# A change to a kernel

A Trainium2 kernel in raw Bass. Each change is traced through the code before it is run; then its result is given, and at the end why.

## The inputs

From the reference program:

~~~python
D_MODEL = 1024
BATCH = 1
SEQ = 512
DEPTH = 2
N_MEM = 256
HEAD_DIM = 64
ROPE_DIM = HEAD_DIM // 4
ROPE_THETA = 500000.0
RMS_EPS = 1e-6
N_TOK_HEADS = 12
N_MEM_HEADS = 4
MIX_WIDTH = (N_TOK_HEADS + N_MEM_HEADS) * HEAD_DIM
MEM_Q = N_MEM_HEADS * HEAD_DIM
D_FF = ((8 * D_MODEL // 3 + 255) // 256) * 256
Q_BLOCK = 128
DSA_KV_RANK = 128
DSA_NOPE = HEAD_DIM - ROPE_DIM
IDX_HEADS = 8
IDX_DIM = 64
DSA_TOPK_MAX = 256
DSA_COLS = [N_TOK_HEADS * HEAD_DIM, DSA_KV_RANK, ROPE_DIM,
            IDX_HEADS * IDX_DIM, IDX_DIM, IDX_HEADS, MEM_Q]
NSA_GROUPS = 2
NSA_HPG = N_TOK_HEADS // NSA_GROUPS
CMP_LEN = 32
CMP_STRIDE = 16
CMP_HIDDEN = 128
SLC_LEN = 64
SLC_TOP_MAX = 16
WIN = 512
NSA_Q_BLOCK = 64
FORCE_SCORE = 1e9
NSA_KV = NSA_GROUPS * HEAD_DIM
NSA_COLS = [N_TOK_HEADS * HEAD_DIM, NSA_KV, NSA_KV, NSA_KV, NSA_KV, NSA_KV, NSA_KV,
            N_TOK_HEADS * 3, MEM_Q]
N_A = (DEPTH + 1) // 2
N_B = DEPTH // 2
N_MIXERS = 2
N_GLA_LAYERS = (DEPTH + 1) // 2
def setup_inputs(seed=0):
    out = dict(first_inputs(seed))
    for name, value in second_inputs(seed + 1).items():
        if name != "x":
            out[name + "_2"] = value
    return out
def setup_inputs(seed=0):
    import zlib
    import numpy as np
    out = dict(_drawn_inputs(seed))
    spreads = {}
    factors = {'mem_norm': 8.0,
     'dsa_ckv_norm': 4.453,
     'nsa_cmp_pos_k': 64.0,
     'gla_b_gate_up_2': 8.0,
     'swa_sinks_2': 8.0,
     'ffn_norm': 3.913,
     'nsa_cmp_pos_v': 5.606,
     'nsa_cmp_k_w1': 4.038,
     'nsa_cmp_k_w2': 3.84}
    for name, (base, spread) in spreads.items():
        noise = np.random.default_rng([zlib.crc32(name.encode()), seed]).standard_normal(out[name].shape)
        drawn = base * np.exp(spread * noise) if base else spread * noise
        out[name] = __import__('jax').numpy.asarray(drawn.astype(out[name].dtype))
    for name, factor in factors.items():
        out[name] = (out[name] * factor).astype(out[name].dtype)
    return out
~~~

## The kernel

This version passes the check below. Parts that the changes do not touch are left out, as marked.

~~~python
import math
from contextlib import ExitStack
import numpy as np
import concourse.bass as bass
from concourse import mybir
F32 = mybir.dt.float32
F32R = mybir.dt.float32r
BF16 = mybir.dt.bfloat16
I32 = mybir.dt.int32
ALU = mybir.AluOpType
ACT = mybir.ActivationFunctionType
AX = mybir.AxisListType
P = 128
SEQ, D, N_MEM, DEPTH = 512, 1024, 256, 2
KT = D // P
TT = SEQ // P
HD, ROPE = 64, 16
TOK_HEADS, MEM_HEADS = 12, 4
RANK, IDX_HEADS, IDX_DIM, TOPK = 128, 8, 64, 128
# ... lines 20 to 24 left out
GLA_HEADS, GLA_CHUNK = 4, 64
N_CHUNK = SEQ // GLA_CHUNK
# ... lines 27 to 31 left out
RING = 4
RAW = 2
AHEAD = RING - 1
GAINS = ["attn0", "attn1", "ffn0", "ffn1", "final", "mem0", "mem1", "mixpre0", "mixpre1", "mixpost0",
# ... lines 36 to 45 stand in the diff
    jobs += [("widx", 1), ("dsa_k", 1), ("dsa_v", 0), ("rope.dsa_k", 0)]
    jobs += [(f"q0.{j}", 1) for j in range(6)] + [(f"rope.q0.{j}", 0) for j in range(6)]
    jobs += [(f"qmem0.{j}", 1) for j in range(2)]
    for l in range(DEPTH):
        if l == 1:
# ... lines 51 to 54 left out
            jobs += [(f"rope.ks{g}", 0) for g in range(2)] + [(f"rope.kw{g}", 0) for g in range(2)]
            jobs += [("cmp_k", 0), ("cmp_v", 0)]
# ... lines 57 to 63 stand in the diff
        jobs += [(f"sum.ffn{l}", 0)]
        jobs += [(f"up{l}.{j}", 1) for j in range(2 * FT)]
        jobs += [(f"down{l}.{j}", 3) for j in range(KT)]
        jobs += [("sum.attn1" if l == 0 else "sum.final", 0)]
# ... lines 68 to 74 stand in the diff
        jobs += [(f"gds{h}.{n}", 0) for n in range(N_CHUNK - 1)]
        jobs += [(f"go{h}.{j}", 0) for j in range(2)] + [(f"gosum{h}", 0)]
    for l in range(DEPTH):
# ... lines 78 to 81 left out
        jobs += [(f"sum.mixpost{l}", 0), (f"sum.mlppre{l}", 0)]
        for half in range(2):
# ... lines 84 to 90 stand in the diff
for _n, (_name, _c) in enumerate(JOBS):
    JOB[_name], CHUNK[_name], SMALL[_name] = _n, _chunks, _small
# ... lines 93 to 100 stand in the diff
STAGED = {"dsa": 0, "mem0": 12, "nsa0": 16, "nsa1": 22, "mem1": 28, "swa0": 32, "swa1": 40}
PER_PAIR = {n: 18 if n.startswith("nsa") else 8 for n, _ in UNITS}
STREAMS = [[("dsa", 6, 0), ("mem0", 1, 0), ("mem0", 1, 1)],
# ... lines 104 to 136 left out
def program(nc, A):
    with ExitStack() as ctx:
        def sb(name, shape, dt=F32, where=ctx):
            return where.enter_context(nc.sbuf_tensor(name, shape, dt))
        def sem(name):
            return ctx.enter_context(nc.semaphore(name))
        x = sb("x", [P, KT, SEQ])
        h_hi = sb("h_hi", [P, KT, SEQ], F32R)
        h_lo = sb("h_lo", [P, KT, SEQ], F32R)
# ... lines 146 to 153 stand in the diff
        ident = sb("ident", [P, P])
        perm = sb("perm", [P, P])
# ... lines 156 to 160 left out
        ones = sb("ones", [P, P])
        eps = sb("eps", [P, 1])
# ... lines 163 to 168 left out
        v_mem = sb("v_mem", [P, DEPTH, 2, 2 * P])
        nmax = sb("nmax", [P, 9])
# ... lines 171 to 178 stand in the diff
            mem_lo = [sb(f"mem_lo{l}", [P, KT, N_MEM], F32R, s) for l in range(DEPTH)]
        with ExitStack() as s:
            q_dsa = sb("q_dsa", [P, TOK_HEADS, SEQ], F32R, s)
            k_dsa = [sb(f"k_dsa_{part}", [P, SEQ], F32R, s) for part in ("hi", "lo")]
            dsa_v = sb("dsa_v", [P, TT, HD], where=s)
            dsa_mask = sb("dsa_mask", [P, TT, SEQ], BF16, s)
            qmem0 = sb("qmem0", [P, 2, SEQ], where=s)
            with ExitStack() as s2:
                q0 = sb("q0", [P, 6, SEQ], where=s2)
                ckv = sb("ckv", [P, SEQ], where=s2)
                ckv_n = sb("ckv_n", [P, SEQ], where=s2)
# ... lines 190 to 201 left out
            act_lo = sb("act_lo", [P, FT, SEQ], F32R, s)
        with ExitStack() as s:
# ... lines 204 to 211 stand in the diff
            c_max = sb("c_max", [P, TT, 1], where=s)
            c_shift = sb("c_shift", [P, TT, 32], where=s)
# ... lines 214 to 232 left out
            gv = sb("gv", [P, TT, D], where=s)
            gsilu = sb("gsilu", [P, KT, SEQ], where=s)
            glr = sb("glr", [P, SEQ], where=s)
# ... lines 236 to 241 left out
            g_o = sb("g_o", [P, 2, SEQ], where=s)
# ... lines 243 to 255 left out
            k_swa = [sb(f"k_swa_{part}", [P, 2, SEQ], F32R, s) for part in ("hi", "lo")]
# ... lines 257 to 267 left out
        consts_in, mem_in, x_in = sem("consts_in"), sem("mem_in"), sem("x_in")
        cmp_in, gla_in, swa_in = sem("cmp_in"), sem("gla_in"), sem("swa_in")
        raw_loaded = [sem(f"raw_loaded{b}") for b in range(RAW)]
        hi_ready, lo_ready = sem("hi_ready"), sem("lo_ready")
        chunks_used = sem("chunks_used")
        small_done = sem("small_done")
# ... lines 274 to 280 stand in the diff
        idx_ready, idx_relu, idx_added, idx_chain = sem("idx_ready"), sem("idx_relu"), sem("idx_added"), sem("idx_chain")
        dsa_masked = sem("dsa_masked")
        q_staged, pos0_staged = sem("q_staged"), sem("pos0_staged")
        q_rounded, q_split, k_rounded, k_split = sem("q_rounded"), sem("q_split"), sem("k_rounded"), sem("k_split")
        scores_ready, max_ready, probs_ready = sem("scores_ready"), sem("max_ready"), sem("probs_ready")
# ... lines 286 to 296 left out
        dve_step, act_step = sem("dve_step"), sem("act_step")
        relu_done, stored = sem("relu_done"), sem("stored")
        def col(name, k=0):
            n = GAINS.index(name) * KT + k if name in GAINS else len(GAINS) * KT + EXTRA.index(name)
            return cols[:, n:n + 1]
# ... lines 302 to 304 left out
        def wait_product(eng, name, later=0):
            chunks = dict(JOBS)[name]
            if chunks:
                eng.wait_ge(chunks_used, CHUNK[name] + chunks + later)
            else:
                eng.wait_ge(small_done, SMALL[name] + 1)
        def of(name):
            return bank[JOB[name] % 2]
# ... lines 313 to 358 left out
        def _(pool):
# ... lines 360 to 363 left out
            def rests(t, end):
                while t < end and t % RING:
                    rest(t)
                    t += 1
                loops = (end - t) // RING
                if loops:
                    with pool.Fori(0, loops) as i:
                        for u in range(RING):
                            rest(t + u, RING, i)
                for t in range(t + loops * RING, end):
                    rest(t)
            def stage(hh, kind, pair, u, i):
# ... lines 376 to 383 left out
                if kind.startswith("nsa"):
                    src = q1[rows, bass.ds(i + 3 * int(kind[3]), 1), :].rearrange("p a n -> p (a n)")
                    nc.gpsimd.tensor_copy(q_pos0[rows, :], src).then_inc(pos0_staged, 1)
                    pool.wait_ge(pos0_staged, 6 * int(kind[3]) + hh + 1 + 2 * i)
                q, head, _ = split_queries(kind)
                src = q[:, bass.ds(head + hh + 2 * i, 1), :].rearrange("p a n -> p (a n)")
# ... lines 390 to 393 left out
            def pair_of_heads(per, at):
                for hh in range(2):
                    if at(per):
# ... lines 397 to 405 stand in the diff
                if last:
# ... lines 407 to 412 stand in the diff
            def bank_free(n, per=0, i=0):
                if per or n >= 2:
                    pe.wait_ge(evacuated[n % 2], n // 2 + per // 2 * i)
            def chunk_ready(t, per=0, i=0):
                pe.wait_ge(lo_ready, t + 1 + per * i)
            def three(out, w, xs, first, last, swap=False):
                (wh, wl), (xh, xl) = w, xs
                for n, (a, b) in enumerate(((wh, xh), (wh, xl), (wl, xh))):
                    if swap:
                        a, b = b, a
                    r = nc.tensor.matmul(out, a, b, start=first and n == 0, stop=last and n == 2)
                return r
            def slot(t, k, width=P):
                return (w_hi[:, t % RING, k * P:k * P + width], w_lo[:, t % RING, k * P:k * P + width])
            def column_tile(name, hs=(h_hi, h_lo), n=SEQ, last=True, norm=None):
# ... lines 428 to 430 left out
                for k in range(KT):
                    if norm:
                        normed(norm, k)
# ... lines 434 to 439 stand in the diff
                chunk_ready(t)
                for a in range(tiles):
                    out = of(name)[:, a * width:(a + 1) * width]
                    for k in range(KT):
                        xs = (hs[0][:, k, a * P:(a + 1) * P], hs[1][:, k, a * P:(a + 1) * P])
                        r = three(out, slot(t, k, width), xs, k == 0, bias is None and k == KT - 1, swap=True)
                    if bias is not None:
# ... lines 447 to 458 stand in the diff
                wait_evacuated(pe, name)
                nc.tensor.matmul(of(job)[:, :], perm[:, :], rope_tile(name)[0], start=True, stop=True).then_inc(small_done, 1)
# ... lines 461 to 468 left out
            def scores(kind, pair, u, i):
                hh, qt, br = attention_unit(kind, u)
# ... lines 471 to 509 left out
            def values(kind, pair, u, i):
# ... lines 511 to 520 left out
                for n, kt in enumerate(kts):
                    if kind == "dsa":
                        v = dsa_v[:, kt, :]
                    elif kind.startswith("mem"):
                        v = v_mem[:, l, kt, (2 * pair + hh) * HD:(2 * pair + hh + 1) * HD]
# ... lines 526 to 532 stand in the diff
                for u in range(4):
# ... lines 534 to 563 left out
            def down(prefix, hi, lo, tiles, per_tile, step):
                n0, t0 = JOB[f"{prefix}.0"], CHUNK[f"{prefix}.0"]
                with pe.Fori(0, KT // step) as i:
                    for j in range(step):
                        bank_free(n0 + j, step, i)
                        for c in range(per_tile):
# ... lines 570 to 575 left out
                            r.then_inc(chunks_used, 1)
            pe.sem_inc(transposed, 2)
            pe.sem_inc(pv_done, 2)
            pe.wait_ge(consts_made, 1)
            sum_squares("mem", N_MEM)
# ... lines 581 to 593 stand in the diff
            rope("kidx")
# ... lines 595 to 625 left out
            for l in range(DEPTH):
                if l == 1:
                    for s_ in ("kc", "vc", "ks", "kw"):
                        for g in range(2):
                            column_tile(f"{s_}{g}", norm="attn1" if f"{s_}{g}" == "kc0" else None)
# ... lines 631 to 643 left out
                    nc.tensor.matmul(of("cmp_k")[:, 0:2 * N_CMP], cmp_w2k[:, :], cmp_hk[:, :], start=True, stop=True).then_inc(small_done, 1)
# ... lines 645 to 647 left out
                        r = nc.tensor.matmul(of("cmp_v")[:, g * HD:(g + 1) * HD], cmp_hv[:, g, :, :].rearrange("p a c -> p (a c)"),
                                             cmp_w2v[:, :], start=True, stop=True)
                    r.then_inc(small_done, 1)
                    column_tile("q1.0")
# ... lines 652 to 665 stand in the diff
                    pe.wait_ge(q_split, 24)
# ... lines 667 to 679 left out
            column_tile("glr", norm="mixpre0")
# ... lines 681 to 685 left out
            for h in range(4):
# ... lines 687 to 694 stand in the diff
                name = f"gket{h}"
                bank_free(JOB[name])
# ... lines 697 to 715 left out
                for j in range(2):
                    name = f"go{h}.{j}"
                    bank_free(JOB[name])
                    for a in range(TT):
                        c0 = h * 2 * P + j * P
                        r = nc.tensor.matmul(of(name)[:, a * P:(a + 1) * P], gv[:, a, c0:c0 + P], attT[:, a, :], start=True, stop=False)
                        for n in (2 * a, 2 * a + 1):
                            if n:
# ... lines 724 to 735 stand in the diff
                    sum_squares("mixpre1")
                    for g in range(2):
                        column_tile(f"sk{g}", norm=None if g else "mixpre1")
# ... lines 739 to 760 left out
        def _(act):
# ... lines 762 to 771 left out
            def product(name, c=None):
                n = dict(JOBS)[name]
                if n:
                    split_ahead(CHUNK[name] + n - 1)
                wait_product(act, name)
            def move(name, out, src=None, func=ACT.Copy, **how):
                product(name)
                nc.scalar.activation(out, of(name)[:, 0:SEQ] if src is None else src, func, **how).then_inc(evacuated[JOB[name] % 2], 1)
            def square(k, name, src, n=SEQ, ready=None, later=0):
# ... lines 781 to 794 stand in the diff
                    n = (qt - 1) * IDX_HEADS + h
# ... lines 796 to 802 left out
            def exponentials(kind, pair, u, i):
                _, qt, br = attention_unit(kind, u)
# ... lines 805 to 905 left out
            for k in range(KT):
                square(k, "attn0", x[:, k, :])
# ... lines 908 to 923 stand in the diff
            move("widx", widx[:, :, :], of("widx")[:, 0:TT * IDX_HEADS].rearrange("p (a n) -> p a n", a=TT),
                 scale=IDX_HEADS ** -0.5 * IDX_DIM ** -0.5)
# ... lines 926 to 942 left out
            for l in range(DEPTH):
                if l == 1:
# ... lines 945 to 968 left out
                    for n in range(4):
                        act.wait_ge(roped, 13 + n)
                        nc.scalar.activation(k_nsa[0][:, n, :], k_raw[:, n, :], ACT.Copy).then_inc(k_rounded, 1)
# ... lines 972 to 974 left out
                    for j in range(6):
# ... lines 976 to 984 stand in the diff
                        move(f"qmem1.{j}", qmem1[:, j, :], scale=SCALE)
                    attention_stream(act, STREAMS[1], attention_begin, pair_of_heads)
# ... lines 987 to 1008 left out
            for h in range(4):
# ... lines 1010 to 1012 left out
                nc.scalar.activation(g_ab[:, :], of(f"gz{h}")[:, :], ACT.Abs, bias=col(f"gla_b{h}")).then_inc(g_absed, 1)
                act.wait_ge(g_absed, h + 1)
# ... lines 1015 to 1030 stand in the diff
                name = f"gket{h}"
                move(name, k_endT[:, :, :], of(name)[:, :].rearrange("p (a n) -> p a n", a=TT))
                for j in range(2):
                    name = f"go{h}.{j}"
                    product(name)
                    if h:
                        act.wait_ge(go_made, 2 * (h - 1) + j + 1)
# ... lines 1038 to 1046 stand in the diff
            for l in range(DEPTH):
                if l == 1:
# ... lines 1049 to 1084 left out
        def _(dve):
            steps = [0]
            def step(ins):
                steps[0] += 1
                ins.then_inc(dve_step, 1)
                dve.wait_ge(dve_step, steps[0])
            def zero_sum(name):
                nc.vector.memset(sqacc[:, :], 0.0).then_inc(sq_added, 1)
            def add_square(k, name, n=SEQ, per=0, i=0):
                b = SUMS.index(name)
                dve.wait_ge(sq_done, KT * b + k + 1 + per * i)
# ... lines 1096 to 1118 stand in the diff
                if ROPES.index(name):
                    dve.wait_ge(roped, ROPES.index(name))
                nc.vector.tensor_tensor(t[:, 0, :], raw, rope_c[:, :], ALU.mult).then_inc(dve_step, 1)
                steps[0] += 1
                job = f"rope.{name}"
# ... lines 1124 to 1279 left out
            def down(prefix, per_tile, step_, name, dst, add):
# ... lines 1281 to 1283 left out
                with dve.Fori(0, KT // step_) as i:
                    for j in range(step_):
# ... lines 1286 to 1288 left out
                        ins = nc.vector.tensor_tensor(d, d, b, ALU.add) if add else nc.vector.tensor_copy(d, b)
# ... lines 1290 to 1299 left out
            nc.vector.tensor_scalar(nsinks[:, :], sinks[:, :], -1.0, None, ALU.mult).then_inc(consts_made, 1)
# ... lines 1301 to 1316 stand in the diff
            wait_evacuated(dve, "widx")
            index_mask(1)
# ... lines 1319 to 1328 left out
            index_top(3)
            dve.wait_ge(roped, 12)
# ... lines 1331 to 1338 stand in the diff
                        nc.vector.memset(v_cmp[32 * a:32 * a + 32, :, TT * HD + a:TT * HD + a + 1], 1.0)
                    dve.wait_ge(cmp_in, 96)
                    for c, s_ in enumerate("kv"):
                        for g in range(2):
                            name = f"{s_}c{g}"
                            wait_product(dve, name)
                            src = of(name)
                            for half in range(2):
# ... lines 1347 to 1351 left out
                                ins = nc.vector.tensor_tensor(out, win, pos, ALU.add)
# ... lines 1353 to 1369 left out
                for j in range(KT):
                    name = f"wo{l}.{j}"
# ... lines 1372 to 1388 stand in the diff
            for h in range(4):
                name = f"gz{h}"
                dve.wait_ge(g_absed, h + 1)
                nc.vector.tensor_scalar(g_la[:, :], of(name)[:, :], col(f"gla_b{h}"), 0.0, ALU.add, ALU.min).then_inc(evacuated[JOB[name] % 2], 1)
# ... lines 1393 to 1410 left out
            for h in range(4):
# ... lines 1412 to 1415 left out
                for n in range(N_CHUNK - 1):
                    name = f"gds{h}.{n}"
                    wait_product(dve, name)
                    src = of(name)[:, 0:2 * P]
                    if n:
                        wait_evacuated(dve, f"gds{h}.{n - 1}")
                        ins = nc.vector.scalar_tensor_tensor(state[:, n + 1, :], state[:, n, :], decay[:, h, n:n + 1], src, ALU.mult, ALU.add)
# ... lines 1423 to 1431 stand in the diff
                    k = 2 * h + j
                    dve.wait_ge(go_rounded, k + 1)
# ... lines 1434 to 1442 stand in the diff
                        nc.vector.tensor_scalar(sq_q[:, j, :], of(name)[:, :], col("swa_b_q", j), SCALE, ALU.add, ALU.mult).then_inc(evacuated[JOB[name] % 2], 1)
# ... lines 1444 to 1452 left out
                for j in range(KT):
# ... lines 1454 to 1457 left out
                    else:
                        ins = nc.vector.tensor_scalar(m[:, j, :], of(name)[:, :], col("swa_b_out", j), None, ALU.add)
# ... lines 1460 to 1485 stand in the diff
    if pad:
# ... lines 1487 to 1504 left out
    q, ckv, k_rope, q_idx, k_idx, w_idx, q_mem = np.split(w, np.cumsum([768, 128, 16, 512, 64, 8]).tolist(), 1)
# ... lines 1506 to 1519 left out
    q, k, vv, g, glr = np.split(w, np.cumsum([512, 512, 1024, 1024]).tolist(), 1)
# ... lines 1521 to 1533 left out
    inv = 500000.0 ** (-np.arange(0, ROPE, 2, dtype=np.float64) / ROPE)
# ... lines 1535 to 1556 left out
        for name, src in (("attn", "attn_norm"), ("ffn", "ffn_norm"), ("mem", "mem_norm"), ("mixpre", "ln_mix_pre_2"),
                          ("mixpost", "ln_mix_post_2"), ("mlppre", "ln_mlp_pre_2"), ("mlppost", "ln_mlp_post_2")):
# ... lines 1559 to 1582 left out
def build(nc, arrays):
    A = {n[3:]: nc.dram_tensor(n, a.shape, mybir.dt.from_np(a.dtype), kind="ExternalInput").ap() for n, a in arrays.items()}
    A["out"] = nc.dram_tensor("out", (KT, P, SEQ), F32, kind="ExternalOutput").ap()
# ... lines 1586 to 1594 left out
~~~

## The check

Each version is built for the chip and then run in the instruction-level simulator with its race detector on. The run must end, and the outputs must be finite and agree with the reference within bounds. A version can fail by a data race, a semaphore race, a deadlock, NaN or inf, wrong values, a read of memory that it has not written, or a refusal by the build. The simulator fills memory that was never written with NaN and refuses most reads of bytes that still belong to an earlier tile.

## Change 1, to the kernel above

~~~diff
--- before.py
+++ after.py
@@ -36,10 +36,12 @@
          "mixpost1", "mlppre0", "mlppre1", "mlppost0", "mlppost1", "swa_b_out", "swa_b_q"]
 EXTRA = ["ckv", "gla_b0", "gla_b1", "gla_b2", "gla_b3", "gla_n0", "gla_n1", "swa_bk0", "swa_bk1"]
 N_COLS = len(GAINS) * KT + len(EXTRA)
+def inverse_of(job):
+    return job.replace("sum", "inv")
 def plan():
     jobs = [("memsum", 0)]
     for l in range(DEPTH):
-        jobs += [(f"mk{l}.{j}", 1) for j in range(2)] + [(f"mv{l}.{j}", 1) for j in range(2)]
+        jobs += [(f"mk{l}.{j}", 1) for j in range(2)] + [(f"mv{l}", 2)]
     jobs += [("sum.attn0", 0)]
     jobs += [("ckv", 1), ("ckvsum", 0), ("kidx", 1)] + [(f"qidx{j}", 1) for j in range(4)]
     jobs += [("rope.kidx", 0)] + [(f"rope.qidx{j}", 0) for j in range(4)]
@@ -57,7 +59,7 @@
             jobs += [("q1.0", 1)]
             for j in range(1, 6):
                 jobs += [(f"q1.{j}", 1), (f"rope.q1.{j - 1}", 0)]
-            jobs += [("vs", 1), ("rope.q1.5", 0), ("vw", 1), ("gates", 1)]
+            jobs += [("vsw.a", 0), ("vsw.b", 2), ("rope.q1.5", 0), ("gates", 1)]
             jobs += [(f"qmem1.{j}", 1) for j in range(2)]
         jobs += [(f"cat{l}.{j}", 0) for j in range(KT)]
         jobs += [(f"wo{l}.{j}", 1) for j in range(KT)]
@@ -68,7 +70,7 @@
     jobs += [("sum.mixpre0", 0), ("glr", 1)]
     jobs += [(f"gk{h}", 1) for h in range(4)] + [(f"gq{h}", 1) for h in range(4)]
     for h in range(4):
-        jobs += [(f"gz{h}", 0), (f"gv{2 * h}", 1), (f"gv{2 * h + 1}", 1)]
+        jobs += [(f"gz{h}", 0), (f"gv{h}.a", 0), (f"gv{h}.b", 2)]
     jobs += [(f"gg{j}", 1) for j in range(KT)]
     for h in range(4):
         jobs += [(f"gket{h}", 0), (f"gatt{h}", 0)]
@@ -84,7 +86,7 @@
             jobs += [(f"mup{l}{half}.{j}", 1) for j in range(HALF_FT)]
             jobs += [(f"mdown{l}{half}.{j}", 2) for j in range(KT)]
         jobs += [(f"sum.mlppost{l}", 0)]
-    return jobs
+    return [j for job in jobs for j in ([job, (inverse_of(job[0]), 0)] if "sum" in job[0] else [job])]
 JOBS = plan()
 JOB, CHUNK, SMALL = {}, {}, {}
 _chunks = _small = 0
@@ -93,8 +95,13 @@
     _chunks += _c
     _small += _c == 0
 N_CHUNKS = _chunks
+ROOTS = [name for name, _ in JOBS if "sum" in name]
+BURSTS = {"mixpre0": "glr", "mlppre0": "mup00.0", "mixpre1": "sk0", "mlppre1": "mup10.0"}
+FIRST = {"mem0": "mk0.0", "mem1": "mk1.0", "attn0": "ckv", "ffn0": "up0.0", "attn1": "kc0", "ffn1": "up1.0", "mixpre0": "glr",
+         "mlppre0": "mup00.0", "mixpre1": "sk0", "mlppre1": "mup10.0"}
 SUMS = ["mem", "attn0", "ffn0", "attn1", "ffn1", "final", "mixpre0", "mixpost0", "mlppre0", "mlppost0",
         "mixpre1", "mixpost1", "mlppre1", "mlppost1"]
+SUMMED = ["mixpost0", "mlppost0", "mixpost1", "mlppost1"]
 NORMS = ["mem0", "mem1", "attn0", "ffn0", "attn1", "ffn1", "mixpre0", "mlppre0", "mixpre1", "mlppre1"]
 UNITS = [("dsa", 48), ("mem0", 16), ("nsa0", 54), ("nsa1", 54), ("mem1", 16), ("swa0", 32), ("swa1", 32)]
 UNIT0 = {n: sum(c for _, c in UNITS[:k]) for k, (n, _) in enumerate(UNITS)}
@@ -146,8 +153,8 @@
         tmp = sb("tmp", [P, 2, SEQ])
         sq = sb("sq", [P, 2, SEQ])
         sqacc = sb("sqacc", [P, SEQ])
-        std = sb("std", [P, SEQ])
-        rstd = sb("rstd", [P, SEQ])
+        diag = sb("diag", [P, SEQ])
+        spare = sb("spare", [P, SEQ])
         w_raw = sb("w_raw", [P, RAW, KT * P])
         w_hi = sb("w_hi", [P, RING, KT * P], F32R)
         w_lo = sb("w_lo", [P, RING, KT * P], F32R)
@@ -171,8 +178,11 @@
         psum_p = sb("psum_p", [P, 9])
         rinv = sb("rinv", [P, 9])
         oscale = sb("oscale", [P, 9])
+        root, inv_root = rinv[:, 0:TT], oscale[:, 0:TT]
+        def norm_tile(k):
+            return (tmp, sq)[k // 2 % 2][:, k % 2, :]
         prob, probT = tmp, sq
-        q_plain, q_pos0 = std, rstd
+        q_plain, q_pos0 = diag, spare
         with ExitStack() as s:
             memx = sb("memx", [P, KT, N_MEM], where=s)
             mem_hi = [sb(f"mem_hi{l}", [P, KT, N_MEM], F32R, s) for l in range(DEPTH)]
@@ -204,8 +214,7 @@
             q1 = sb("q1", [P, 6, SEQ], where=s)
             qmem1 = sb("qmem1", [P, 2, SEQ], where=s)
             k_nsa = [sb(f"k_nsa_{part}", [P, 4, SEQ], F32R, s) for part in ("hi", "lo")]
-            vs = sb("vs", [P, TT, P], where=s)
-            vw = sb("vw", [P, TT, P], where=s)
+            v_nsa = sb("v_nsa", [P, TT, 2 * P], where=s)
             gates = sb("gates", [P, TT, 3 * TOK_HEADS], where=s)
             k_cmp = sb("k_cmp", [P, 2 * N_CMP], where=s)
             v_cmp = sb("v_cmp", [P, 2, TT * HD + TT], where=s)
@@ -274,7 +283,9 @@
         evacuated = [sem(f"evacuated{b}") for b in range(2)]
         consts_made = sem("consts_made")
         sq_done, sq_added = sem("sq_done"), sem("sq_added")
-        h_made, h_rounded, h_ready = sem("h_made"), sem("h_rounded"), sem("h_ready")
+        h_made, h_rounded = sem("h_made"), sem("h_rounded")
+        h_ready = [sem("h_ready_even"), sem("h_ready_odd")]
+        diag_ready = sem("diag_ready")
         act_made, act_rounded, act_ready = sem("act_made"), sem("act_rounded"), sem("act_ready")
         x_normed, x_added = sem("x_normed"), sem("x_added")
         ckv_normed, roped = sem("ckv_normed"), sem("roped")
@@ -397,9 +408,36 @@
                         kind, pair, u, i = at((hh + 1) * per // 2 - 1)
                         pool.wait_ge(scores_ready, UNIT0[kind] + pair * per + u + 1 + per * i)
                         stage(hh, *at(per))
-            start = 0
-            for passes, after, heads, last in ((STREAMS[0], "wo0.0", 12, "qmem0.1"), (STREAMS[1], "wo1.0", 24, "qmem1.1"),
-                                               (STREAMS[2], "mix1.0", 40, None)):
+            def add_squares(name):
+                b = SUMS.index(name)
+                pool.wait_ge(small_done, SMALL[f"sum.{SUMS[b - 1]}"] + 1)
+                nc.gpsimd.memset(sqacc[:, :], 0.0).then_inc(sq_added, 1)
+                for k in range(KT):
+                    pool.wait_ge(sq_done, KT * b + k + 1)
+                    pool.wait_ge(sq_added, 9 * b + k + 1)
+                    nc.gpsimd.tensor_tensor(sqacc[:, :], sqacc[:, :], sq[:, k % 2, :], ALU.add).then_inc(sq_added, 1)
+            def rest_of_norm(name, hi, lo, n=SEQ):
+                for k in range(1, KT, 2):
+                    pool.wait_ge(h_rounded, KT * NORMS.index(name) + k + 1)
+                    nc.gpsimd.tensor_tensor(lo[:, k, :], norm_tile(k)[:, 0:n], hi[:, k, :].bitcast(F32), ALU.subtract).then_inc(h_ready[1], 1)
+            def norms(start, names):
+                for name in names:
+                    end = CHUNK[FIRST[name]] + AHEAD
+                    if name == "mem1":
+                        end = start
+                    rests(start, end)
+                    start = end
+                    if name in BURSTS:
+                        add_squares(name)
+                    if name.startswith("mem"):
+                        rest_of_norm(name, mem_hi[int(name[3])], mem_lo[int(name[3])], N_MEM)
+                    else:
+                        rest_of_norm(name, h_hi, h_lo)
+                return start
+            start = norms(0, ["mem0", "mem1", "attn0"])
+            for passes, after, heads, last, names in ((STREAMS[0], "wo0.0", 12, "qmem0.1", ["ffn0", "attn1"]),
+                                                      (STREAMS[1], "wo1.0", 24, "qmem1.1", ["ffn1", "mixpre0", "mlppre0", "mixpre1"]),
+                                                      (STREAMS[2], "mix1.0", 40, None, ["mlppre1"])):
                 rests(start, CHUNK[after] + AHEAD)
                 start = CHUNK[after] + AHEAD
                 pool.wait_ge(q_split, heads)
@@ -407,6 +445,7 @@
                     for name in (last[:-1] + "0", last):
                         wait_evacuated(pool, name)
                 attention_stream(pool, passes, attention_begin, pair_of_heads)
+                start = norms(start, names)
             rests(start, N_CHUNKS)
         @block.tensor
         def _(pe):
@@ -434,6 +473,18 @@
                     r = three(of(name)[:, 0:n], slot(t, k), (hs[0][:, k, :], hs[1][:, k, :]), k == 0, last and k == KT - 1)
                 if last:
                     r.then_inc(chunks_used, 1)
+            def token_tiles(name, chunks, tiles, hs=(h_hi, h_lo)):
+                t = CHUNK[name]
+                assert t % RING < RING - 1
+                bank_free(JOB[name])
+                chunk_ready(t + 1)
+                for n, a in enumerate(tiles):
+                    for k in range(KT):
+                        w = [part[:, t % RING:t % RING + 2, k * P:(k + 1) * P] for part in (w_hi, w_lo)]
+                        xs = (hs[0][:, k, a * P:(a + 1) * P], hs[1][:, k, a * P:(a + 1) * P])
+                        out = of(name)[:, n * 2 * P:(n + 1) * 2 * P].rearrange("p (c n) -> p c n", c=2)
+                        r = three(out, w, xs, k == 0, k == KT - 1, swap=True)
+                r.then_inc(*((chunks_used, 2) if chunks else (small_done, 1)))
             def token_tile(name, hs=(h_hi, h_lo), tiles=TT, width=P, bias=None):
                 t = CHUNK[name]
                 bank_free(JOB[name])
@@ -447,12 +498,21 @@
                         r = nc.tensor.matmul(out, one_row[0:1, :], bias, start=False, stop=True)
                 r.then_inc(chunks_used, 1)
             def normed(name, k):
-                pe.wait_ge(h_ready, KT * NORMS.index(name) + k + 1)
+                pe.wait_ge(h_ready[k % 2], KT // 2 * NORMS.index(name) + k // 2 + 1)
+            def sum_of(job, sources, n=SEQ):
+                bank_free(JOB[job])
+                for a in range(n // P):
+                    for c, src in enumerate(sources):
+                        r = nc.tensor.matmul(of(job)[:, a:a + 1], src[:, a * P:(a + 1) * P], ones[:, 0:1],
+                                             start=c == 0, stop=c == len(sources) - 1)
+                r.then_inc(small_done, 1)
+                job = inverse_of(job)
+                bank_free(JOB[job])
+                pe.wait_ge(diag_ready, ROOTS.index(job.replace("inv", "sum")) + 1)
+                nc.tensor.matmul(of(job)[:, 0:n], ones[:, :], diag[:, 0:n], start=True, stop=True).then_inc(small_done, 1)
             def sum_squares(name, n=SEQ):
-                job = "memsum" if name == "mem" else f"sum.{name}"
-                bank_free(JOB[job])
                 pe.wait_ge(sq_added, 9 * (SUMS.index(name) + 1))
-                nc.tensor.matmul(of(job)[:, 0:n], ones[:, :], sqacc[:, 0:n], start=True, stop=True).then_inc(small_done, 1)
+                sum_of("memsum" if name == "mem" else f"sum.{name}", [sqacc], n)
             def rope(name):
                 job = f"rope.{name}"
                 bank_free(JOB[job])
@@ -526,7 +586,7 @@
                     elif kind.startswith("swa"):
                         v = sv[:, kt, l * HD:(l + 1) * HD]
                     else:
-                        v = (vs if br == 1 else vw)[:, kt, l * HD:(l + 1) * HD]
+                        v = v_nsa[:, kt, (br - 1) * P + l * HD:(br - 1) * P + (l + 1) * HD]
                     r = nc.tensor.matmul(o_bank[g % 2][:, 0:HD], probT[:, g % 2, n * P:(n + 1) * P], v, start=n == 0, stop=n == len(kts) - 1)
                 r.then_inc(pv_done, 1)
             def attention_begin(at):
@@ -581,13 +641,11 @@
             for l in range(DEPTH):
                 for j in range(2):
                     column_tile(f"mk{l}.{j}", (mem_hi[l], mem_lo[l]), N_MEM, norm=None if j else f"mem{l}")
-                for j in range(2):
-                    token_tile(f"mv{l}.{j}", (mem_hi[l], mem_lo[l]), 2)
+                token_tiles(f"mv{l}", 2, range(2), (mem_hi[l], mem_lo[l]))
             sum_squares("attn0")
             column_tile("ckv", norm="attn0")
-            bank_free(JOB["ckvsum"])
             wait_evacuated(pe, "ckv")
-            nc.tensor.matmul(of("ckvsum")[:, :], ones[:, :], sq[:, 0, :], start=True, stop=True).then_inc(small_done, 1)
+            sum_of("ckvsum", [sq[:, 0, :]])
             column_tile("kidx")
             for j in range(4):
                 column_tile(f"qidx{j}")
@@ -652,14 +710,14 @@
                     for j in range(1, 6):
                         column_tile(f"q1.{j}")
                         rope(f"q1.{j - 1}")
-                    token_tile("vs")
+                    token_tiles("vsw.a", 0, (0, 1))
+                    token_tiles("vsw.b", 2, (2, 3))
                     rope("q1.5")
-                    token_tile("vw")
                     token_tile("gates", width=3 * TOK_HEADS)
                     for j in range(2):
                         column_tile(f"qmem1.{j}")
                     pe.wait_ge(roped, len(ROPES))
-                    for name in ("cmp_k", "cmp_v", "vs", "vw"):
+                    for name in ("cmp_k", "cmp_v", "vsw.a", "vsw.b"):
                         wait_evacuated(pe, name)
                     for j in range(2):
                         wait_evacuated(pe, f"qmem1.{j}")
@@ -687,8 +745,8 @@
                 bank_free(JOB[f"gz{h}"])
                 wait_evacuated(pe, "glr")
                 nc.tensor.matmul(of(f"gz{h}")[:, :], w_gate[:, h * P:(h + 1) * P], glr[0:16, :], start=True, stop=True).then_inc(small_done, 1)
-                token_tile(f"gv{2 * h}")
-                token_tile(f"gv{2 * h + 1}")
+                token_tiles(f"gv{h}.a", 0, (0, 1))
+                token_tiles(f"gv{h}.b", 2, (2, 3))
             for j in range(KT):
                 column_tile(f"gg{j}")
             for h in range(4):
@@ -724,12 +782,9 @@
                                 r = nc.tensor.matmul(of(name)[:, n * GLA_CHUNK:(n + 1) * GLA_CHUNK], state[:, n, j * P:(j + 1) * P],
                                                      gq[:, h, n * GLA_CHUNK:(n + 1) * GLA_CHUNK], start=False, stop=n % 2 == 1)
                     r.then_inc(small_done, 1)
-                name = f"gosum{h}"
-                bank_free(JOB[name])
                 for j in range(2):
                     wait_evacuated(pe, f"go{h}.{j}")
-                    r = nc.tensor.matmul(of(name)[:, :], ones[:, :], sq[:, j, :], start=j == 0, stop=j == 1)
-                r.then_inc(small_done, 1)
+                sum_of(f"gosum{h}", [sq[:, j, :] for j in range(2)])
             pe.wait_ge(go_split, KT)
             for l in range(DEPTH):
                 if l == 1:
@@ -781,14 +836,16 @@
                 b = 9 * SUMS.index(name)
                 if b or k >= 2:
                     act.wait_ge(sq_added, b + k if k >= 2 else b)
+                if name == "attn0" and k < 2:
+                    act.wait_ge(h_ready[k], KT)
                 nc.scalar.activation(sq[:, k % 2, 0:n], src, ACT.Square).then_inc(sq_done, 1)
-            def deviation(job, n=SEQ):
+            def deviation(job, n=SEQ, scale=1.0):
                 product(job)
-                nc.scalar.activation(std[:, 0:n], of(job)[:, 0:n], ACT.Sqrt, bias=eps[:, 0:1]).then_inc(evacuated[JOB[job] % 2], 1)
+                nc.scalar.activation(root[:, 0:n // P], of(job)[:, 0:n // P], ACT.Sqrt, scale=scale, bias=eps[:, 0:1]).then_inc(evacuated[JOB[job] % 2], 1)
             def round_norm(name, hi, n=SEQ):
                 for k in range(KT):
                     act.wait_ge(h_made, KT * NORMS.index(name) + k + 1)
-                    nc.scalar.activation(hi[:, k, :], tmp[:, k % 2, 0:n], ACT.Copy).then_inc(h_rounded, 1)
+                    nc.scalar.activation(hi[:, k, :], norm_tile(k)[:, 0:n], ACT.Copy).then_inc(h_rounded, 1)
             def index_relu(qt):
                 n_ = (qt + 1) * P
                 for h in range(IDX_HEADS):
@@ -908,16 +965,14 @@
             for l in range(DEPTH):
                 for j in range(2):
                     move(f"mk{l}.{j}", k_mem[:, l, j, :], of(f"mk{l}.{j}")[:, 0:N_MEM])
-                for j in range(2):
-                    move(f"mv{l}.{j}", v_mem[:, l, :, j * P:(j + 1) * P], of(f"mv{l}.{j}")[:, 0:2 * P].rearrange("p (a n) -> p a n", a=2))
+                move(f"mv{l}", v_mem[:, l, :, :], of(f"mv{l}")[:, :].rearrange("p (a n) -> p a n", a=2))
             deviation("sum.attn0")
             round_norm("attn0", h_hi)
             product("ckv")
             nc.scalar.activation(ckv[:, :], of("ckv")[:, :], ACT.Copy).then_inc(act_step, 1)
             act.wait_ge(sq_added, 9 * (SUMS.index("attn0") + 1))
             nc.scalar.activation(sq[:, 0, :], of("ckv")[:, :], ACT.Square, scale=math.sqrt(D // RANK) if math.sqrt(D // RANK).is_integer() else 1.0).then_inc(evacuated[JOB["ckv"] % 2], 1)
-            product("ckvsum")
-            nc.scalar.activation(std[:, :], of("ckvsum")[:, :], ACT.Sqrt, scale=float(D // RANK), bias=eps[:, 0:1]).then_inc(evacuated[JOB["ckvsum"] % 2], 1)
+            deviation("ckvsum", scale=float(D // RANK))
             move("kidx", kidx[:, :])
             for j in range(4):
                 move(f"qidx{j}", qidx[:, j, :])
@@ -976,9 +1031,9 @@
                         move(f"q1.{j}", q1[:, j, :], scale=SCALE)
                         if j >= 2:
                             round_rotated(j - 2)
-                    move("vs", vs[:, :, :], of("vs")[:, :].rearrange("p (a n) -> p a n", a=TT))
+                    move("vsw.a", v_nsa[:, 0:2, :], of("vsw.a")[:, :].rearrange("p (a n) -> p a n", a=2))
                     round_rotated(4)
-                    move("vw", vw[:, :, :], of("vw")[:, :].rearrange("p (a n) -> p a n", a=TT))
+                    move("vsw.b", v_nsa[:, 2:4, :], of("vsw.b")[:, :].rearrange("p (a n) -> p a n", a=2))
                     round_rotated(5)
                     move("gates", gates[:, :, :], of("gates")[:, 0:TT * 3 * TOK_HEADS].rearrange("p (a n) -> p a n", a=TT), ACT.Sigmoid)
                     for j in range(2):
@@ -1015,16 +1070,16 @@
                 nc.scalar.activation(g_ab[:, :], g_ab[:, :], ACT.Exp, scale=-1.0).then_inc(act_step, 1)
                 act.wait_ge(act_step, 2 + h)
                 nc.scalar.activation(g_ab[:, :], g_ab[:, :], ACT.Ln, bias=1.0).then_inc(g_logged, 1)
-                name = f"gv{2 * h}"
-                move(name, gv[:, :, 2 * h * P:(2 * h + 1) * P], of(name)[:, :].rearrange("p (a n) -> p a n", a=TT))
+                name = f"gv{h}.a"
+                move(name, gv[:, 0:2, 2 * h * P:(2 * h + 2) * P], of(name)[:, :].rearrange("p (a n) -> p a n", a=2))
                 act.wait_ge(g_cummed, 2 * h + 2)
                 act.wait_ge(g_gated, 3 * h)
                 nc.scalar.activation(g_exp[:, :], g_cum[:, :], ACT.Exp, scale=1.0 / GATE_NORM).then_inc(g_exped, 1)
                 nc.scalar.activation(g_inv, g_cum[:, :], ACT.Exp, scale=-1.0 / GATE_NORM).then_inc(g_exped, 1)
                 act.wait_ge(g_diffed, h + 1)
                 nc.scalar.activation(g_end, g_end, ACT.Exp, scale=1.0 / GATE_NORM).then_inc(g_exped, 1)
-                name = f"gv{2 * h + 1}"
-                move(name, gv[:, :, (2 * h + 1) * P:(2 * h + 2) * P], of(name)[:, :].rearrange("p (a n) -> p a n", a=TT))
+                name = f"gv{h}.b"
+                move(name, gv[:, 2:4, 2 * h * P:(2 * h + 2) * P], of(name)[:, :].rearrange("p (a n) -> p a n", a=2))
             for j in range(KT):
                 move(f"gg{j}", gsilu[:, j, :], func=ACT.Silu)
             for h in range(4):
@@ -1038,9 +1093,7 @@
                         wait_product(act, f"gosum{h - 1}")
                     nc.scalar.activation(g_o[:, j, :], of(name)[:, :], ACT.Copy).then_inc(act_step, 1)
                     nc.scalar.activation(sq[:, j, :], of(name)[:, :], ACT.Square).then_inc(evacuated[JOB[name] % 2], 1)
-                name = f"gosum{h}"
-                product(name)
-                nc.scalar.activation(std[:, :], of(name)[:, :], ACT.Sqrt, scale=float(KT // 2), bias=eps[:, 0:1]).then_inc(evacuated[JOB[name] % 2], 1)
+                deviation(f"gosum{h}", scale=float(KT // 2))
                 for j in range(2):
                     act.wait_ge(go_made, 2 * h + j + 1)
                     nc.scalar.activation(h_hi[:, 2 * h + j, :], tmp[:, j, :], ACT.Copy).then_inc(go_rounded, 1)
@@ -1096,23 +1149,34 @@
                 dve.wait_ge(sq_added, 9 * b + k + 1 + per * i)
                 nc.vector.tensor_tensor(sqacc[:, 0:n], sqacc[:, 0:n], sq[:, k % 2, 0:n], ALU.add).then_inc(sq_added, 1)
             def inverse(job, n=SEQ):
+                a = n // P
                 wait_evacuated(dve, job)
-                step(nc.vector.reciprocal(rstd[:, 0:n], std[:, 0:n]))
-            def norm(name, src, hi, lo, n=SEQ):
-                b = KT * NORMS.index(name)
+                step(nc.vector.reciprocal(inv_root[:, 0:a], root[:, 0:a]))
+                nc.vector.scalar_tensor_tensor(diag[:, 0:n].rearrange("p (a n) -> p a n", a=a), ident[:, :].unsqueeze(1).to_broadcast([P, a, P]),
+                                               float(D), inv_root[:, 0:a].unsqueeze(2).to_broadcast([P, a, P]), ALU.mult, ALU.mult).then_inc(diag_ready, 1)
+                wait_product(dve, inverse_of(job))
+                return of(inverse_of(job))[:, 0:n]
+            def release(job):
+                dve.sem_inc(evacuated[JOB[inverse_of(job)] % 2], 1)
+            def norm(name, src, hi, lo, rstd, n=SEQ):
+                b = NORMS.index(name)
                 def whole(k):
-                    nc.vector.scalar_tensor_tensor(tmp[:, k % 2, 0:n], src[:, k, :], col(name, k), rstd[:, 0:n],
-                                                   ALU.mult, ALU.mult).then_inc(h_made, 1)
+                    if k >= 4:
+                        dve.wait_ge(h_ready[k % 2], KT // 2 * b + k // 2 - 1)
+                    nc.vector.scalar_tensor_tensor(norm_tile(k)[:, 0:n], src[:, k, :], col(name, k), rstd, ALU.mult, ALU.mult).then_inc(h_made, 1)
                 if b:
-                    dve.wait_ge(h_ready, b)
+                    for part in range(2):
+                        dve.wait_ge(h_ready[part], KT // 2 * b)
                 whole(0)
                 whole(1)
-                for k in range(KT):
-                    dve.wait_ge(h_rounded, b + k + 1)
-                    nc.vector.tensor_tensor(lo[:, k, :], tmp[:, k % 2, 0:n], hi[:, k, :].bitcast(F32), ALU.subtract).then_inc(h_ready, 1)
+                for k in range(0, KT, 2):
                     if k + 2 < KT:
-                        dve.wait_ge(h_ready, b + k + 1)
                         whole(k + 2)
+                    dve.wait_ge(h_rounded, KT * b + k + 1)
+                    nc.vector.tensor_tensor(lo[:, k, :], norm_tile(k)[:, 0:n], hi[:, k, :].bitcast(F32), ALU.subtract).then_inc(h_ready[0], 1)
+                    if k + 2 < KT:
+                        whole(k + 3)
+                dve.wait_ge(h_made, KT * (b + 1))
             def rope(name):
                 raw, out, t = rope_tile(name)
                 wait_evacuated(dve, name)
@@ -1301,16 +1365,19 @@
             zero_sum("mem")
             for k in range(KT):
                 add_square(k, "mem", N_MEM)
-            inverse("memsum", N_MEM)
+            rstd = inverse("memsum", N_MEM)
             for l in range(DEPTH):
-                norm(f"mem{l}", memx, mem_hi[l], mem_lo[l], N_MEM)
+                norm(f"mem{l}", memx, mem_hi[l], mem_lo[l], rstd, N_MEM)
+            release("memsum")
             zero_sum("attn0")
             for k in range(KT):
                 add_square(k, "attn0")
-            inverse("sum.attn0")
-            norm("attn0", x, h_hi, h_lo)
-            inverse("ckvsum")
-            nc.vector.scalar_tensor_tensor(ckv_n[:, :], ckv[:, :], col("ckv"), rstd[:, :], ALU.mult, ALU.mult).then_inc(ckv_normed, 1)
+            norm("attn0", x, h_hi, h_lo, inverse("sum.attn0"))
+            release("sum.attn0")
+            rstd = inverse("ckvsum")
+            nc.vector.scalar_tensor_tensor(ckv_n[:, :], ckv[:, :], col("ckv"), rstd, ALU.mult, ALU.mult).then_inc(ckv_normed, 1)
+            dve.wait_ge(ckv_normed, 1)
+            release("ckvsum")
             index_top(0)
             for name in ROPES[0:6]:
                 rope(name)
@@ -1331,8 +1398,8 @@
             attention_stream(dve, STREAMS[0], attention_begin, pair_of_heads)
             for l in range(DEPTH):
                 if l == 1:
-                    inverse("sum.attn1")
-                    norm("attn1", x, h_hi, h_lo)
+                    norm("attn1", x, h_hi, h_lo, inverse("sum.attn1"))
+                    release("sum.attn1")
                     nc.vector.memset(cmp_hv[:, :, :, N_CMP:32], 0.0)
                     step(nc.vector.memset(v_cmp[:, :, :], 0.0))
                     for a in range(TT):
@@ -1372,17 +1439,17 @@
                     wait_product(dve, name)
                     nc.vector.tensor_tensor(x[:, j, :], x[:, j, :], of(name)[:, :], ALU.add).then_inc(evacuated[JOB[name] % 2], 1)
                     add_square(j, f"ffn{l}")
-                inverse(f"sum.ffn{l}")
-                norm(f"ffn{l}", x, h_hi, h_lo)
+                norm(f"ffn{l}", x, h_hi, h_lo, inverse(f"sum.ffn{l}"))
+                release(f"sum.ffn{l}")
                 up_gated(l)
                 down(f"down{l}", 3, 4, "attn1" if l == 0 else "final", x, True)
-            inverse("sum.final")
-            zero_sum("mixpre0")
+            rstd = inverse("sum.final")
             for k in range(KT):
-                nc.vector.scalar_tensor_tensor(x[:, k, :], x[:, k, :], col("final", k), rstd[:, :], ALU.mult, ALU.mult).then_inc(x_normed, 1)
-                add_square(k, "mixpre0")
-            inverse("sum.mixpre0")
-            norm("mixpre0", x, h_hi, h_lo)
+                nc.vector.scalar_tensor_tensor(x[:, k, :], x[:, k, :], col("final", k), rstd, ALU.mult, ALU.mult).then_inc(x_normed, 1)
+            dve.wait_ge(x_normed, KT)
+            release("sum.final")
+            norm("mixpre0", x, h_hi, h_lo, inverse("sum.mixpre0"))
+            release("sum.mixpre0")
             nc.vector.memset(attT[:, :, :], 0.0)
             step(nc.vector.memset(g_reset[:, :], 1.0))
             step(nc.vector.memset(g_reset[:, :].rearrange("p (n c) -> p n c", c=GLA_CHUNK)[:, :, 0:1], 0.0))
@@ -1423,9 +1490,11 @@
                     else:
                         ins = nc.vector.tensor_copy(state[:, 1, :], src)
                     ins.then_inc(evacuated[JOB[name] % 2], 1)
-                inverse(f"gosum{h}")
+                rstd = inverse(f"gosum{h}")
                 for j in range(2):
-                    step(nc.vector.scalar_tensor_tensor(tmp[:, j, :], g_o[:, j, :], col(f"gla_n{j}"), rstd[:, :], ALU.mult, ALU.mult))
+                    step(nc.vector.scalar_tensor_tensor(tmp[:, j, :], g_o[:, j, :], col(f"gla_n{j}"), rstd, ALU.mult, ALU.mult))
+                    if j:
+                        release(f"gosum{h}")
                     wait_evacuated(dve, f"gg{2 * h + j}")
                     nc.vector.tensor_tensor(tmp[:, j, :], tmp[:, j, :], gsilu[:, 2 * h + j, :], ALU.mult).then_inc(go_made, 1)
                 for j in range(2):
@@ -1434,9 +1503,10 @@
                     nc.vector.tensor_tensor(h_lo[:, k, :], tmp[:, j, :], h_hi[:, k, :].bitcast(F32), ALU.subtract).then_inc(go_split, 1)
             for l in range(DEPTH):
                 if l == 1:
-                    inverse("sum.mixpre1")
+                    rstd = inverse("sum.mixpre1")
                     nc.vector.memset(one_row[:, :], 1.0)
-                    norm("mixpre1", x, h_hi, h_lo)
+                    norm("mixpre1", x, h_hi, h_lo, rstd)
+                    release("sum.mixpre1")
                     for j in range(KT):
                         name = f"sq{j}"
                         wait_product(dve, name)
@@ -1460,26 +1530,27 @@
                     ins.then_inc(evacuated[JOB[name] % 2], 1)
                     add_square(j, f"mixpost{l}")
                 def add_normed(name):
+                    rstd = inverse(f"sum.{name}")
+                    first = steps[0]
+                    def scaled(k):
+                        steps[0] += 1
+                        nc.vector.scalar_tensor_tensor(tmp[:, k % 2, :], m[:, k, :], col(name, k), rstd, ALU.mult, ALU.mult).then_inc(dve_step, 1)
+                    scaled(0)
                     for k in range(KT):
-                        step(nc.vector.scalar_tensor_tensor(tmp[:, k % 2, :], m[:, k, :], col(name, k), rstd[:, :], ALU.mult, ALU.mult))
+                        if k + 1 < KT:
+                            if k:
+                                dve.wait_ge(x_added, KT * SUMMED.index(name) + k)
+                            scaled(k + 1)
+                        dve.wait_ge(dve_step, first + k + 1)
                         nc.vector.tensor_tensor(x[:, k, :], x[:, k, :], tmp[:, k % 2, :], ALU.add).then_inc(x_added, 1)
-                inverse(f"sum.mixpost{l}")
-                zero_sum(f"mlppre{l}")
+                    release(f"sum.{name}")
                 add_normed(f"mixpost{l}")
-                for k in range(KT):
-                    add_square(k, f"mlppre{l}")
-                inverse(f"sum.mlppre{l}")
-                norm(f"mlppre{l}", x, h_hi, h_lo)
+                norm(f"mlppre{l}", x, h_hi, h_lo, inverse(f"sum.mlppre{l}"))
+                release(f"sum.mlppre{l}")
                 for half in range(2):
                     up_relu(l, half)
                     down(f"mdown{l}{half}", 2, 2, f"mlppost{l}" if half else None, m, half == 1)
-                inverse(f"sum.mlppost{l}")
-                if l == 0:
-                    zero_sum("mixpre1")
                 add_normed(f"mlppost{l}")
-                if l == 0:
-                    for k in range(KT):
-                        add_square(k, "mixpre1")
 def by_columns(w):
     k, n = w.shape
     pad = -n % P
~~~

### Trace

1. Hunks in order.
- `inverse_of`; `mv{l}` takes 2 chunks in one job; `vsw.a/.b` and `gv{h}.a/.b` pair two chunks; each "sum" job is followed by an "inv" job.
- Tables `ROOTS`, `FIRST`, `BURSTS`, `SUMMED`.
- `std/rstd` become `diag/spare`; `root/inv_root` lie in `rinv/oscale`; `norm_tile` cycles over four slots of `tmp` and `sq`.
- `vs/vw` become `v_nsa`. `h_ready` is split even/odd; `diag_ready` is new.
- Pool takes four square sums and the odd `lo` halves.
- PE: `token_tiles`, `sum_of`. ACT: `deviation` on [P,4], and a new wait in `square`.
- DVE: `inverse`, `release`, `norm`, `add_normed`.

2. Chunk numbers. `mv0` has t=2 and `mv1` t=6. The earlier chunks end at 24 after `qmem0`; `wo0` ends at 32, `up0` (44) at 76, `down0` at 100. Eight for kc/vc/ks/kw, as the column-tile loop shows, end at 108, and `q1` ends at 114, so `vsw` has t=114, 114%4=2. Layer 1 then runs to 195, `glr` is 195, gk/gq end at 204, and `gv` has t=204, 206, 208, 210. All satisfy `assert t % RING < RING - 1`, and two adjacent slots never wrap.

3. `token_tiles` shapes. Moving operand [P,2,128], output `[:, n*256:(n+1)*256]` as [P,2,128], stationary 128 token columns: 256 moving columns, two groups filling one 2 KiB bank. Does the second group's start spoil the first? The Trainium skill's PSUM page says first_mm clears bits, not data, over the bank; the first group is already complete, so nothing is lost. The moves with `a=2` put 256 columns per token tile, matching `v_mem`, `v_nsa` and `gv`. In `values`, `(br-1)*P + l*HD` picks vs for br 1 and vw for br 2.

4. Can a two-chunk job starve? `vsw.a` needs chunk t+1, yet `product("vsw.a")` splits nothing. The body of `split_ahead` is left out; with the lead that `AHEAD`=3 implies, `q1.5` at t-1 has already split through t+2. For `vsw.b`, splitting to t+4 needs slot t free, which PE frees by `then_inc(chunks_used, 2)` without needing anything beyond t+1. No cycle appears under that reading. An increment of 2 meets the skill's short rule that compute semaphores go by 1; the code already has `pe.sem_inc(transposed, 2)`, but that is not an engine instruction, so a little risk remains here.

5. Sum and inverse arithmetic. For each token tile a, `sum_of` forms `src.T @ ones[:,0:1]`, [128,1]. The scales D/RANK for `ckvsum` and KT//2 for `gosum` imply `ones` holds 1/D (its fill is left out). The root is then the rms; `diag = ident*D*inv_root`; `ones.T @ diag` gives inv_root broadcast to all partitions. For `gosum`, column a runs both sources before column a+1 starts, so no open group loses its bits.

6. Bank turns. memsum is job 0 (bank 0), meminv job 1 (bank 1), mk0.0 job 2, mk0.1 job 3. mk0.0 waits for the deviation; mk0.1 waits for `release("memsum")` after both memory norms. Those norms need only DVE, ACT and Pool, so there is no cycle. `sum.attn0`, `ckv`, `ckvsum` and `kidx` alternate in the same way. `ROOTS` is in job order and the visible `inverse` calls have that order.

7. `release` is a sequencer increment; might it pass an unfinished read of PSUM? `norm` ends with `dve.wait_ge(h_made, KT*(b+1))`; ckv waits `ckv_normed`; final waits `x_normed` KT; the GLA branch uses `step`; `add_normed` has waited `dve_step` at first+8. Each read is finished before its increment.

8. `norm` by hand, b=0: whole(0), whole(1); k=0: whole(2), lo0, whole(3); k=2: whole(4) after even ≥1, lo2, whole(5) after odd ≥1; k=4: whole(6) after even ≥2, lo4, whole(7) after odd ≥2; k=6: lo6. Slot k equals slot k-4, whose `lo` is the (k//2-1)th of its parity: the count is right. Pool's k=1 waits `h_rounded` ≥2, and ACT rounds in order from `h_made`. The next norm waits both parities at 4b. PE's `normed` at k=7 needs odd ≥4b+4. All agree.

9. `sq` is now a norm tile. Could the attn0 squares overwrite mem1's k=6 or 7 tile? `act.wait_ge(h_ready[k], KT)` with KT=8 is 4 for each of two norms per parity: this covers slots 0 and 1. The later ckv square follows `product("ckv")`, hence all of h. Other square runs follow PE products that read all of h or, for mixpre0, `sq_added` ≥54.

10. `sqacc` changes engine. Pool's memset waits for the previous sum matmul via `small_done`. For mixpre0, b=6: memset raises `sq_added` to 55; add k waits 55+k and raises to 56+k, ending at 63=9*7. ACT's k=2 square waits 56, which is add 0. PE waits 63. The DVE `zero_sum` calls for mixpre, mlppre and mixpre1 are removed, so no double count. A later DVE zero follows that norm's `inverse`.

11. Pool's order: can it block a norm? rests(0,3) precedes the mem0 odd halves, so ACT must split chunks 0 to 2 before rounding mem0; the lines from 805 to 905 that decide this are left out. For attn0 the end is 8+3=11, so chunks to 10, exactly 7+3 by the presumed lead. Chunk C+2 needs only C-2 used. After attention the starts rise: `wo0.0+3`, `up0.0+3`, `kc0+3`, then `wo1.0+3`.

12. `root` and `inv_root` share attention's scalars, and `diag` shares q_plain. After attention the chain through wo and the sum matmul orders them; before it Pool waits `q_split`. Between norms `wait_product` on inv ends the diag reads, and `go_made` orders successive GLA roots.

13. `add_normed`: scaled(k+1) waits `x_added` ≥ 8*index+k, meaning adds 0..k-1 are complete, which frees its slot. Add k waits `dve_step` first+k+1. The `SUMMED` order equals the execution order.

14. Operands. The `rstd` argument is the one PSUM tensor input of each DVE instruction; Pool touches only SBUF; space is unchanged (v_nsa equals vs plus vw).

15. Weighing: no fault survives in the printed lines. The riskiest new access is Pool's late read of `norm_tile` against DVE's rewrite, closed by `dve.wait_ge(h_ready[k % 2], KT // 2 * b + k // 2 - 1)`. What remains is a deadlock from the unseen initial split, or a builder objection. The forecast is a pass.

Verdict before the run: it passes the check (chance of passing: 77 in 100).

### Result

The version passed the check.

## Why change 1 passed

A near version failed with a data race:

~~~text
RaceCondition: Single-core race (core 0)
WRITE(sq) without proper synchronization with prior op READ(sq) which is DVE instruction #40, but this WRITE is only synchronized with DVE instructions through #39.
Prior Instruction I-12562 : DVE TensorTensor wait:S[h_rounded]>=15 out=[dt.float32r@mem_lo1_set+1536:[[2048, 128], [1, 256]]] in=[dt.float32@sq_set:[[1024, 128], [1, 256]], dt.float32@mem_hi1_set+1536:[[2048, 128], [1, 256]]] op=AluOpType.subtract  update:S[h_ready_even]++1
[cut]
~~~

From that version to this one:

~~~diff
--- before.py
+++ after.py
@@ -837,4 +837,6 @@
                 if b or k >= 2:
                     act.wait_ge(sq_added, b + k if k >= 2 else b)
+                if name == "attn0" and k < 2:
+                    act.wait_ge(h_ready[k], KT)
                 nc.scalar.activation(sq[:, k % 2, 0:n], src, ACT.Square).then_inc(sq_done, 1)
             def deviation(job, n=SEQ, scale=1.0):
~~~

The easiest place to break is the hand-over of `sq`. The old `norm` and `round_norm` used `tmp[:, k % 2, ...]`, so ACT could begin the attn0 squares while a memory norm was still unfinished. Now `norm_tile(6)` and `norm_tile(7)` are `sq[:, 0]` and `sq[:, 1]`.

For attn0 with k < 2, `square` otherwise waits only for `sq_added` ≥ 9, which the memory sum reaches before the memory norms start. ACT's own rounding of tiles 6 and 7 does not show that their `lo` subtractions have read `sq`.

The near version's message names that pair on slot 0. The prior read is DVE's subtract into `mem_lo1_set+1536`, which is k=6 at 256 columns a tile, waiting `h_rounded>=15` (8+6+1) and raising `h_ready_even`. The message does not print the unordered WRITE(sq), but the added wait stands only before the attn0 squares with k < 2, and of these k=0 writes slot 0.

The only differing lines are `if name == "attn0" and k < 2:` and `act.wait_ge(h_ready[k], KT)`. Each norm raises each parity four times, so 8 means both memory norms are done. Even 8 covers DVE's read of tile 6, and odd 8 covers Pool's read of tile 7; a failure of that second pair alone is not run. The rule, that a write must be synchronized with another engine's prior read of the same bytes, comes from the message.

On a chip. No chip run of this version is shown, and a pass in the simulator leaves that open.

The trace in hindsight. The forecast was right. Step 9 decided it: it asked whether the attn0 squares could overwrite "mem1's k=6 or 7 tile" and closed that with the line the near version lacks, with the count 4 per parity for each of two norms.

Step 15 named another access as riskiest, Pool's read against DVE's rewrite; its closing line also holds.

Step 4 and step 11 presumed the body of `split_ahead` and lines 805 to 905, and step 5 inferred the fill of `ones`. The pass settles the deadlock and builder doubts of steps 4 and 15 for the checker only.

To carry over. When a scratch buffer gains a second use, check that its next writer is ordered behind the last reads of that new use, by a wait on each reader's semaphore or on a product that itself waited for them, with the count summed over all earlier rounds and every engine that reads covered.
